# Keeping the 13-slot work pool alive through the attention phase, preloading the Fourier output weights into it, and starting the interleaved output projection earlier

A Trainium2 kernel in Tile, reviewed for correctness before it was run.

## The reference

~~~python
import jax, jax.numpy as jnp
from jax import lax
import numpy as np
D_MODEL = 1024
BATCH = 1
SEQ = 256
DEPTH = 1
DEC_BATCH = 1
DEC_SEQ = 2048
PAST_LEN = 128
GRID_W = 64
WIN_ROWS = 8
WIN_COLS = 16
NA_HEADS = 8
NA_HEAD_DIM = D_MODEL // 16
NA_WIDTH = NA_HEADS * NA_HEAD_DIM
F_GROUPS = 8
F_GROUP_DIM = D_MODEL // 16
F_WIDTH = F_GROUPS * F_GROUP_DIM
MIX_WIDTH = NA_WIDTH + F_WIDTH
IN_WIDTH = 4 * NA_WIDTH + 2 * F_WIDTH
Q_BLOCK_COLS = 16
N_COL_BLOCKS = GRID_W // Q_BLOCK_COLS
K_SLAB_COLS = 2 * Q_BLOCK_COLS
RMS_EPS = 1e-6
NEG_INF = -1e30
kernel_name = 'hybrid_na_fourier_encoder'
def rms_norm(x, g):
    xf = x.astype(jnp.float32)
    inv = lax.rsqrt(jnp.mean(xf * xf, axis=-1, keepdims=True) + RMS_EPS)
    return (xf * inv * g.astype(jnp.float32)).astype(x.dtype)
def _column_geometry():
    q_cols = np.arange(GRID_W).reshape(N_COL_BLOCKS, Q_BLOCK_COLS)
    win_start = np.clip(q_cols - WIN_COLS // 2, 0, GRID_W - WIN_COLS)
    slab_start = np.clip(np.arange(N_COL_BLOCKS) * Q_BLOCK_COLS - WIN_COLS // 2,
                         0, GRID_W - K_SLAB_COLS)
    slab_cols = slab_start[:, None] + np.arange(K_SLAB_COLS)[None, :]
    kc = slab_cols[:, None, :]
    valid = (kc >= win_start[:, :, None]) & (kc < win_start[:, :, None] + WIN_COLS)
    col_off = np.clip(kc - q_cols[:, :, None] + WIN_COLS - 1, 0, 2 * WIN_COLS - 2)
    return slab_cols, valid, col_off
def neighbourhood_attention(q, k, v, rpb):
    b, s, _ = q.shape
    rows = s // GRID_W
    kr = min(WIN_ROWS, rows)
    slab_cols, valid, col_off = _column_geometry()
    to_grid = lambda t: t.reshape(b, rows, GRID_W, NA_HEADS, NA_HEAD_DIM)
    qg, kg, vg = to_grid(q), to_grid(k), to_grid(v)
    bias_table = rpb.astype(jnp.float32)
    scale = NA_HEAD_DIM ** -0.5
    def one_row(r):
        rs = jnp.clip(r - kr // 2, 0, rows - kr)
        q_row = lax.dynamic_index_in_dim(qg, r, axis=1, keepdims=False)
        q_blk = q_row.reshape(b, N_COL_BLOCKS, Q_BLOCK_COLS, NA_HEADS, NA_HEAD_DIM)
        k_slab = lax.dynamic_slice_in_dim(kg, rs, kr, axis=1)[:, :, slab_cols]
        v_slab = lax.dynamic_slice_in_dim(vg, rs, kr, axis=1)[:, :, slab_cols]
        logits = jnp.einsum('bjqhd,bijkhd->bhjqik', q_blk, k_slab).astype(jnp.float32) * scale
        row_off = rs + jnp.arange(kr) - r + WIN_ROWS - 1
        bias = bias_table[:, row_off[None, None, :, None], col_off[:, :, None, :]]
        logits = jnp.where(valid[:, :, None, :], logits + bias, NEG_INF)
        shp = logits.shape
        p = jax.nn.softmax(logits.reshape(shp[:4] + (kr * K_SLAB_COLS,)), axis=-1).reshape(shp)
        out = jnp.einsum('bhjqik,bijkhd->bjqhd', p.astype(v.dtype), v_slab)
        return out.reshape(b, GRID_W, NA_WIDTH)
    out = lax.map(one_row, jnp.arange(rows))
    return jnp.swapaxes(out, 0, 1).reshape(b, s, NA_WIDTH)
def fourier_mix(u, w_f, b_f):
    b, s, _ = u.shape
    ug = u.astype(jnp.float32).reshape(b, s, F_GROUPS, F_GROUP_DIM)
    spec = jnp.fft.fft2(ug, axes=(1, 3), norm='ortho')
    mixed = spec.real.reshape(b, s, F_WIDTH).astype(u.dtype)
    return mixed @ w_f + b_f
def encoder_layer(x, w_in, rpb, w_fourier, b_fourier, g_pre, g_na, g_f, w_out, g_post):
    h = rms_norm(x, g_pre)
    proj = h @ w_in
    q, k, v, z_a, u_f, z_f = jnp.split(
        proj, [NA_WIDTH, 2 * NA_WIDTH, 3 * NA_WIDTH, 4 * NA_WIDTH, 4 * NA_WIDTH + F_WIDTH], axis=-1)
    y_a = neighbourhood_attention(q, k, v, rpb)
    y_f = fourier_mix(u_f, w_fourier, b_fourier)
    mixed = jnp.concatenate([rms_norm(y_a, g_na) * jax.nn.silu(z_a),
                             rms_norm(y_f, g_f) * jax.nn.silu(z_f)], axis=-1)
    out = mixed @ w_out
    return x + rms_norm(out, g_post)
def setup_inputs(seed: int = 0) -> dict:
    key = jax.random.key(seed)
    ks = jax.random.split(key, 12)
    f32 = jnp.float32
    nrm = lambda k, shp: jax.random.normal(k, shp, f32)
    return {
        'x_prompt': nrm(ks[0], (BATCH, SEQ, D_MODEL)),
        'x_sample': nrm(ks[1], (DEC_BATCH, DEC_SEQ, D_MODEL)),
        'w_in': nrm(ks[2], (DEPTH, D_MODEL, IN_WIDTH)) * D_MODEL ** -0.5,
        'rpb': nrm(ks[3], (DEPTH, NA_HEADS, 2 * WIN_ROWS - 1, 2 * WIN_COLS - 1)) * 0.5,
        'w_fourier': nrm(ks[4], (DEPTH, F_WIDTH, F_WIDTH)) * F_WIDTH ** -0.5,
        'b_fourier': nrm(ks[5], (DEPTH, F_WIDTH)) * 0.01,
        'g_pre': 1.0 + 0.1 * nrm(ks[6], (DEPTH, D_MODEL)),
        'g_na': 1.0 + 0.1 * nrm(ks[7], (DEPTH, NA_WIDTH)),
        'g_f': 1.0 + 0.1 * nrm(ks[8], (DEPTH, F_WIDTH)),
        'w_out': nrm(ks[9], (DEPTH, MIX_WIDTH, D_MODEL)) * MIX_WIDTH ** -0.5,
        'g_post': 1.0 + 0.1 * nrm(ks[10], (DEPTH, D_MODEL)),
    }
def reference(x_prompt, x_sample, w_in, rpb, w_fourier, b_fourier, g_pre, g_na, g_f, w_out, g_post):
    y_prompt = x_prompt
    y_sample = x_sample
    for l in range(DEPTH):
        y_prompt = encoder_layer(y_prompt, w_in[l], rpb[l], w_fourier[l], b_fourier[l],
                                 g_pre[l], g_na[l], g_f[l], w_out[l], g_post[l])
        y_sample = encoder_layer(y_sample, w_in[l], rpb[l], w_fourier[l], b_fourier[l],
                                 g_pre[l], g_na[l], g_f[l], w_out[l], g_post[l])
    return (y_prompt, y_sample)
_drawn_inputs = setup_inputs
def setup_inputs(seed=0):
    import zlib
    import numpy as np
    out = dict(_drawn_inputs(seed))
    spreads = {}
    factors = {'b_fourier': 7.811}
    for name, (base, spread) in spreads.items():
        noise = np.random.default_rng([zlib.crc32(name.encode()), seed]).standard_normal(out[name].shape)
        drawn = base * np.exp(spread * noise) if base else spread * noise
        out[name] = __import__('jax').numpy.asarray(drawn.astype(out[name].dtype))
    for name, factor in factors.items():
        out[name] = (out[name] * factor).astype(out[name].dtype)
    return out
~~~

## The kernel before

This version passed the check below.

Parts that the change does not touch are left out, as marked.

~~~python
from collections import deque
from contextlib import ExitStack
import numpy as np
import concourse.bacc as bacc
import concourse.bass as bass
import concourse.tile as tile
from concourse import mybir
from concourse.bass_utils import run_bass_kernel_spmd
F32 = mybir.dt.float32
F32R = mybir.dt.float32r
I32 = mybir.dt.int32
AF = mybir.ActivationFunctionType
ALU = mybir.AluOpType
PSUM = bass.MemoryType.PSUM
DRAM = bass.MemoryType.DRAM
TP, TS = 256, 2048
T = TP + TS
D = 1024
KC = 8
NA = 512
EPS = 1e-6
BIG = 1e30
NCOL = 1154
NG = 13
ORDER = [0, 1, 8, 2, 3, 4, 5, 6, 7]
LAG = 2
FS = 3
YS = 0
FN = 5
YB = 3
FR = 8
FR0 = 7
AS = 8
XP = range(3, 14, 2)
AR = 24
WS0 = 1
PB = 2
WB = 2
EB = 3
MEND = 59
SQ = 288
MJ = 0
SJ = 1
LASTN = 3
TD = 6
MAN = {mybir.EngineType.Activation, mybir.EngineType.DVE, mybir.EngineType.Pool, mybir.EngineType.SP}
def constants():
    c = {}
    c["ident"] = np.eye(128, dtype=np.float32)
    n1 = np.arange(128)
    f1 = np.zeros((128, 128))
# ... lines 52 to 154 left out
def rsqrt_act(nc, pool, dst, ssum, n, scale):
    s = pool.tile([128, n], F32, tag="rs", name="rs")
    nc.vector.tensor_scalar(s, ssum, scale, EPS, ALU.mult, ALU.add)
    y = pool.tile([128, n], F32, tag="ry", name="ry")
    nc.scalar.activation(y, s, AF.Sqrt)
    nc.vector.reciprocal(y, y)
    t = pool.tile([128, n], F32, tag="rt", name="rt")
    newton(nc, y, s, t)
    nc.vector.tensor_tensor(out=dst, in0=y, in1=t, op=ALU.mult)
def mm3(nc, out, lh, ll, rh, rl, first, last):
    nc.tensor.matmul(out, lh, rh, start=first, stop=False)
    nc.tensor.matmul(out, lh, rl, start=False, stop=False)
    nc.tensor.matmul(out, ll, rh, start=False, stop=last)
def build(tc, A, O):
    nc = tc.nc
    es = ExitStack()
    es.enter_context(tc.manual_schedule(engines={mybir.EngineType.PE}))
    cst = es.enter_context(tc.tile_pool(name="cst", bufs=1))
    dr = es.enter_context(tc.tile_pool(name="dr", bufs=1, space=DRAM))
    qD = dr.tile([4, 128, T], F32, name="qD")
    kD = dr.tile([4, 128, T], F32, name="kD")
    vD = dr.tile([2, 36, 32, 512], F32, name="vD")
    zD = dr.tile([2, 512, T], F32, name="zD")
    ZD = dr.tile([128, 16, 512], F32, name="ZD")
    uD = dr.tile([TP, 512], F32, name="uD")
    invD = dr.tile([1, T], F32, name="invD")
    sD = dr.tile([1, T], F32, name="sD")
    oD = dr.tile([T, D], F32, name="oD")
    yD = dr.tile([2, 4, 128, T], F32, name="yD")
    woD = dr.tile([2, 2, 4, 128, D], F32, name="woD")
    ident = cst.tile([128, 128], F32, name="ident")
    ones = cst.tile([128, 1], F32, name="ones")
    nc.vector.memset(ones, 1.0)
    gpre = cst.tile([128, KC], F32, name="gpre")
    gpq = cst.tile([128, KC], F32, name="gpq")
    gmix = cst.tile([128, KC], F32, name="gmix")
    bfs = cst.tile([128, 4], F32, name="bfs")
    invt = cst.tile([128, 18], F32, name="invt")
    invu = cst.tile([128, 16], F32, name="invu")
    invf = cst.tile([128, 18], F32, name="invf")
    inva = cst.tile([128, 18], F32, name="inva")
    dnyq = cst.tile([128, 2], F32, name="dnyq")
    cm = cst.tile([128, 2, 40], F32, name="cm")
    rmask = cst.tile([128, 11], F32, name="rmask")
    pf = ExitStack()
    gp = pf.enter_context(tc.tile_pool(name="gp", bufs=NG))
    ph = ExitStack()
    hp = ph.enter_context(tc.tile_pool(name="hp", bufs=1))
    st = ph.enter_context(tc.tile_pool(name="st", bufs=2))
    ps = es.enter_context(tc.tile_pool(name="ps", bufs=3, space=PSUM))
    mmc = [0]
    def mmt(n):
        x = mmc[0] % 5 > 2
        mmc[0] += 1
        return ps.tile([128, n], F32, tag="t" if x else "a", name="mm", bufs=2 if x else 3)
    hH = hp.tile([128, KC, T], F32R, name="hH")
    hL = hp.tile([128, KC, T], F32R, name="hL")
    raw = hp.tile([128, 2, 2, 512], F32, tag="ib", name="raw")
    def gt(shape, dtype, name):
        return gp.tile(shape, dtype, tag="g", name=name)
    def load(shape, src, name):
        t = gt(shape, F32, name)
        nc.sync.dma_start(t, src)
        return t
    def split(raw, shape, g, eng):
        eng.tensor_tensor(out=raw, in0=raw, in1=g.unsqueeze(2).to_broadcast(shape), op=ALU.mult)
        wh = gt(shape, F32R, "wh")
        nc.scalar.copy(wh, raw)
        wl = gt(shape, F32R, "wl")
        nc.vector.tensor_tensor(out=wl, in0=raw, in1=wh.bitcast(F32), op=ALU.subtract)
        return wh, wl
    US = [128, 2, 512]
    def load_w(name, kp):
        nc.sync.dma_start(raw[:, kp % 2], A[name][kp])
    def w_tiles():
        return gt(US, F32R, "wh"), gt(US, F32R, "wl")
    def fold_u(kp):
        t = gt(US, F32, "uc")
        gj = raw[:, kp % 2].rearrange("p k (g j) -> p k g j", j=64)
        hgs = t.rearrange("p k (h g s) -> p k h g s", h=2, s=32)
        for k in range(2):
            nc.scalar.copy(hgs[:, k, :, :, 0], gj[:, k, :, ::32].rearrange("p g h -> p h g"))
        for h, op in ((0, ALU.add), (1, ALU.subtract)):
            nc.gpsimd.tensor_tensor(out=hgs[:, :, h, :, 1:], in0=gj[:, :, :, 1:32], in1=gj[:, :, :, 63:32:-1], op=op)
        return t
    def split_w(w, kp, ks=range(2), src=None):
        wh, wl = w
# ... lines 242 to 251 left out
    warm = cst.tile([128, 1], F32, name="warm")
# ... lines 253 to 268 left out
    def x_square(c):
        xr = xs[c]
        nc.scalar.activation(xr, xr, AF.Square)
        sq = st.tile([128, 128], F32, tag="sq", name="sq", bufs=4)
        nc.vector.tensor_reduce(out=sq, in_=xr.rearrange("p k t -> p t k"), axis=mybir.AxisListType.X, op=ALU.add)
        return sq
    def v_mm(c, kps):
        if c not in vps:
            vps[c] = ps.tile([128, 512], F32, tag="b", name="pv", bufs=2) if c % 7 > 4 else mmt(512)
# ... lines 278 to 283 left out
    def v_out(c):
        o = st.tile([128, 512], F32, tag="f", name="vo", bufs=3)
        nc.scalar.activation(o, vps.pop(c), AF.Copy, scale=invt[:, c:c + 1])
        nc.sync.dma_start(vD[c % 2, c // 2 * 4:c // 2 * 4 + 4].rearrange("r c e -> (r c) e"), o)
    def stats(c):
        p = ps.tile([128, 2], F32, tag="c", name="pst", bufs=1)
# ... lines 290 to 292 left out
    f1 = st.tile([128, 128], F32, name="f1", bufs=1)
    f1h = st.tile([128, 128], F32R, name="f1h", bufs=1)
    f1l = st.tile([128, 128], F32R, name="f1l", bufs=1)
# ... lines 296 to 301 left out
    load_w("wv", 2)
    xs.append(xload(2))
    split_w(wv[1], 1)
    x_split(1)
    load_w("wv", 3)
    xs.append(xload(3))
    split_w(wv[2], 2)
    x_split(2)
# ... lines 310 to 313 left out
    for c in range(18):
# ... lines 315 to 318 left out
        if c + 4 < 18:
            xs.append(xload(c + 4))
        if c > 2:
            v_mm(c, range(4))
        if c % 2 == 1:
            stats(c - 1)
        if c % 2 == 0 and c > 1:
            v_out(c - 2)
            v_out(c - 1)
        if c == 5:
            for t, n in ((ident, "ident"), (gmix, "gmix"), (bfs, "bf"), (dnyq, "dnyq"), (rmask, "rmask"), (f1, "f1")):
                nc.sync.dma_start(t, A[n])
            nc.sync.dma_start(cm, A["cmask"].rearrange("p (b x) -> p b x", b=2))
# ... lines 332 to 337 left out
        if c in (14, 16):
            uc.append(fold_u(c // 2 - 7))
            load_w("wu", c // 2 - 5)
        if c in (15, 17):
            uw.append(w_tiles())
            split_w(uw[-1], c // 2 - 7, src=uc[-1])
        if c == 17:
            nc.sync.dma_start(invD.rearrange("o (t p) -> p (o t)", p=128), invt)
            nc.sync.dma_start(invu, invD[0:1, TP:].rearrange("o (p n) -> p (o n)", n=16))
    v_out(16)
    v_out(17)
    man.close()
    pend = []
    def u_stage1(n2, uh, ul):
        pz = ps.tile([128, 512], F32, tag="b", name="pz", bufs=2)
        mm3(nc, pz, f1h, f1l, uh, ul, True, True)
        z = st.tile([128, 512], F32, tag="f", name="z", bufs=3)
        nc.vector.tensor_copy(z, pz)
        nc.sync.dma_start(ZD[:, n2, :], z)
    def u_mm(g, p, ks):
        cols = slice(g * 128, g * 128 + 128) if g < 2 else slice(TP + g - 2, T, 16)
        for k in ks:
            wh, wl = uw[k // 2]
            mm3(nc, p, hH[:, k, cols], hL[:, k, cols], wh[:, k % 2, :], wl[:, k % 2, :], k == 0, k == KC - 1)
    def u_out(g, p):
        if pend:
            u_stage1(*pend.pop())
        if g < 2:
            o = st.tile([128, 512], F32, tag="f", name="uo", bufs=3)
            nc.scalar.activation(o, p, AF.Copy, scale=invt[:, g:g + 1])
            nc.sync.dma_start(uD[g * 128:g * 128 + 128, :], o)
            return
        n2 = g - 2
        uh = st.tile([128, 512], F32R, tag="fh", name="uh", bufs=2)
        nc.scalar.activation(uh, p, AF.Copy, scale=invu[:, n2:n2 + 1])
        ul = st.tile([128, 512], F32R, tag="ul", name="ul", bufs=1)
        nc.vector.scalar_tensor_tensor(out=ul, in0=p, scalar=invu[:, n2:n2 + 1], in1=uh.bitcast(F32),
                                       op0=ALU.mult, op1=ALU.subtract)
        pend.append((n2, uh, ul))
    BS = [128, KC, 128]
    uw += [w_tiles() for x in range(2)]
    for gs in (range(4), *((g,) for g in range(4, 14)), range(14, 18)):
        ps_ = [mmt(512) for g in gs]
        for g, p in zip(gs, ps_):
            u_mm(g, p, range(4))
        if gs[0] == 0:
            for x in (2, 3):
                split_w(uw[x], x, src=fold_u(x))
            inv_bc = hp.tile([128, T], F32, tag="ib", name="inv_bc")
            nc.sync.dma_start(inv_bc, pbc(invD[0:1, :]))
        if gs[0] == 14:
            nraw = load(BS, A["wz"][0], "wr")
            nw = split(nraw, BS, gpre, nc.gpsimd)
# ... lines 391 to 393 left out
    CH = [slice(0, 256)] + [slice(TP + 512 * i, TP + 512 * i + 512) for i in range(4)]
    for b in range(16):
# ... lines 396 to 400 left out
        if b % 2 == 0:
            wraw = load([128, D], A["wo"][hf, c], "wr")
        else:
            g = gmix[:, hf * 4 + c:hf * 4 + c + 1]
            oh = gt([128, D], F32R, "wh")
            nc.scalar.activation(oh, wraw, AF.Copy, scale=g)
            ol = gt([128, D], F32R, "wl")
            nc.vector.scalar_tensor_tensor(out=ol, in0=wraw, scalar=g, in1=oh.bitcast(F32), op0=ALU.mult,
                                           op1=ALU.subtract)
            nc.sync.dma_start(woD[hf, 0, c], oh.bitcast(F32))
            nc.sync.dma_start(woD[hf, 1, c], ol.bitcast(F32))
        rows = slice(blk * 128, blk * 128 + 128)
        for cs in CH:
# ... lines 414 to 419 left out
            f = st.tile([128, 512], F32, tag="f", name="f", bufs=3)
# ... lines 421 to 426 left out
            else:
                for i in range(2):
                    half = lambda a: a.rearrange("p (a b r c) -> p a b r c", b=2, r=4, c=32)[:, :, i]
                    nc.vector.tensor_tensor(
                        out=f[:, :n].rearrange("p (a r b c) -> p a r b c", r=4, b=2, c=32)[:, :, :, i],
# ... lines 432 to 453 left out
    kp = es.enter_context(tc.tile_pool(name="kp", bufs=2, side="right"))
    tp = es.enter_context(tc.tile_pool(name="tp", bufs=1, side="right"))
    jl = es.enter_context(tc.tile_pool(name="jl", bufs=3, side="right"))
    pq_ = ExitStack()
    sqp = pq_.enter_context(tc.tile_pool(name="sqp", bufs=1, side="right"))
    sqs = sqp.tile([128, T], F32, name="sqs")
    ab = pf.enter_context(tc.tile_pool(name="ab", bufs=1))
    ptb = [ps.tile([128, 512], F32, tag="t", name="ptb", bufs=2) for i in range(2)]
# ... lines 462 to 464 left out
    sm = pg.enter_context(tc.tile_pool(name="smF", bufs=1))
    f256 = sm.tile([128, 2, 258], F32, name="f256")
    nc.sync.dma_start(f256, A["f256"])
    up = sm.tile([128, 2, 512], F32, name="up")
    nc.sync.dma_start(up, uD.rearrange("(t p) c -> p t c", p=128))
    cs2 = sm.tile([128, 2, 64], F32, name="cs2")
    nc.sync.dma_start(cs2, A["cs"])
    c32 = sm.tile([128, 4, 96], F32, name="c32")
    nc.sync.dma_start(c32, A["c32"])
    wf = sm.tile([128, 4, 512], F32, name="wf")
    nc.sync.dma_start(wf, A["wf"])
    AB = []
    for m in range(2):
        AB.append([ab.tile([128, 2, NCOL], F32R, name=f"ab{x}{m}") for x in "hl"])
    a32 = ab.tile([96, NCOL], F32R, name="a32")
    AC = [[x[:, c % 2] for x in AB[c // 2]] for c in range(4)]
# ... lines 481 to 496 left out
    def stage2(gq, zg, c):
# ... lines 498 to 500 left out
        p = ps.tile([np_, 4, 64], F32, tag="c" if x else "b", name="pab", bufs=1 if x else 2)
# ... lines 502 to 505 left out
        if gq == 0:
            p = ps.tile([np_, 1], F32, tag="a", name="pny")
            dft(p, c, [(zg[0], dnyq[:, m:m + 1])])
            split_ab(c, lambda a: a[:, 1024:1025], p)
        if gq == 2:
            p = ps.tile([np_, 129], F32, tag="a", name="pup")
            dft(p, c, [(up[:, t], f256[:, t, 129 * m:129 * m + 129]) for t in range(2)])
            split_ab(c, lambda a: a[:, 1025:1154], p)
    PQ = []
    w32 = ab.tile([96, 512], F32R, name="w32")
    def pq(m):
        h = gt([128, 2, 512], F32R, "pqh")
        l = gt([128, 2, 512], F32R, "pql")
        for c in range(2):
            p = ps.tile([128, 512], F32, tag="a", name="ppq")
# ... lines 521 to 524 left out
    def pq32():
        p = ps.tile([96, 512], F32, tag="a", name="ppq")
# ... lines 527 to 540 left out
    KQ = T // 4
    def load_k(pr):
        kh = kp.tile([128, T], F32R, tag="kh", name="kh")
        kl = kp.tile([128, T], F32R, tag="kl", name="kl")
# ... lines 545 to 553 left out
    def load_t(pr):
        tt = tp.tile([128, 2, 2, 480], F32, tag="tt", name="tt")
# ... lines 556 to 565 left out
    def get_v(pr, key):
        if (pr, key) not in vmain:
            t = jl.tile([128, 2, 128], F32, tag="vm", name="vm", bufs=6)
# ... lines 569 to 573 left out
    def units_of(pr):
        units = []
        for rb in ORDER:
# ... lines 577 to 586 left out
            for b in range(2):
                units.append((g, b))
        return units
    def prep(g):
        rb, pr = g["rb"], g["pr"]
        cs = slice(pr * 128, pr * 128 + 128)
        ts = slice(rb * 256, rb * 256 + 256)
        qh = jl.tile([128, 256], F32R, tag="qh", name="qh", bufs=3)
        ql = jl.tile([128, 256], F32R, tag="ql", name="ql", bufs=3)
# ... lines 596 to 598 left out
        ve = jl.tile([88, 2, 128], F32, tag="ve", name="ve", bufs=3)
# ... lines 600 to 603 left out
        za = jl.tile([128, 256], F32, tag="za", name="za", bufs=3)
# ... lines 605 to 610 left out
    U = [units_of(pr) for pr in range(4)]
# ... lines 612 to 617 left out
    tin = tp.tile([128, 2, 2, 440], F32, tag="ti", name="ti")
    for d, x in jobs:
        nc.sync.dma_start(d, x)
    for b in range(2):
        for h in range(2):
            mask_t(ttn, b, h)
            mask_i(tin, ttn, b, h)
    prep(U[0][0][0])
    prep(U[0][2][0])
    split_q(U[0][0][0])
    pg = ExitStack()
    sm = pg.enter_context(tc.tile_pool(name="smY", bufs=2))
    sqy = pq_.enter_context(tc.tile_pool(name="sqy", bufs=1, side="right"))
    m0 = sm.tile([128, 1], F32, name="m0", bufs=1)
    y0 = sqy.tile([128, 2, 4, 128], F32, name="y0")
    fn = []
    for e in range(4):
        Y = sqy.tile([128, T], F32, tag="Y", name="Y", bufs=1)
        for ti in (2, 0, 1):
            n = 386 if ti == 2 else 384
            cs = slice(384 * ti, 384 * ti + n)
            p1 = ps.tile([128, 512], F32, tag="a", name="py1")
            p2 = ps.tile([128, 512], F32, tag="b", name="py2", bufs=2)
            es_ = slice(e * 128, e * 128 + 128)
            for m, p in ((0, p1), (1, p2)):
                if m == 0:
                    nc.tensor.matmul(p[:, :n], w32[:, es_], a32[:, cs], start=True, stop=False)
                for c in range(2):
                    mm3(nc, p[:, :n], PQ[m][0][:, c, es_], PQ[m][1][:, c, es_],
                        AB[m][0][:, c, cs], AB[m][1][:, c, cs], m == 1 and c == 0, c == 1)
            t1 = sm.tile([128, 386], F32, tag="t1", name="t1", bufs=3)
            nc.scalar.activation(t1[:, :n], p1[:, :n], AF.Identity, bias=bfs[:, e:e + 1])
            if e == 0 and ti == 2:
                nc.scalar.activation(m0, t1[:, 0:1], AF.Exp, scale=0.0)
            def comb(out, sl, op, view=None):
# ... lines 653 to 659 left out
            l0 = 1 if ti else 0
            Y3 = Y[:, TP:].rearrange("p (k l) -> p k l", l=128)
            comb(Y3[:, k20:k20 + nk, l0:64], slice(0, nk * 64), ALU.subtract, lambda a: v3(a)[:, :, l0:64])
            kend = 15 - k20 - nk
            comb(Y3[:, 15 - k20:kend if kend >= 0 else None:-1, 127:64:-1], slice(0, nk * 64), ALU.add,
                 lambda a: v3(a)[:, :, 1:64])
            Yt = Y[:, TP:].rearrange("p (k l) -> p k l", l=64)
            col = lambda a: a.rearrange("p (k l) -> p k l", l=64)[:, :, 0:1]
            if ti == 0:
# ... lines 669 to 674 left out
            else:
                comb(Yt[:, 9:17:2, 0:1], slice(0, 256), ALU.subtract, col)
                comb(Yt[:, 23:15:-2, 0:1], slice(0, 256), ALU.add, col)
                comb(Y[:, TP + 1024:TP + 1025], slice(256, 257), ALU.subtract)
                comb(Y[:, 0:129], slice(257, 386), ALU.subtract)
                comb(Y[:, 255:128:-1], slice(258, 385), ALU.add)
                nc.sync.dma_start(yD[1, e, :, :TP], Y[:, :TP])
            if e == 3 and ti == 2:
                sq = sm.tile([128, SQ], F32, tag="sqf", name="sqf", bufs=2)
                nc.scalar.activation(sq[:, :TP], Y[:, :TP], AF.Square)
                nc.vector.tensor_tensor(out=sqs[:, :TP], in0=sqs[:, :TP], in1=sq[:, :TP], op=ALU.add)
                nc.gpsimd.tensor_tensor(out=y0[:, 0, 3], in0=Y[:, :128], in1=y0[:, 1, 3], op=ALU.mult)
            if e == 2 and ti == 2:
                nc.sync.dma_start(y0[:, 0, :3], yD[1, :3, :, :128].rearrange("c p t -> p c t"))
                nc.sync.dma_start(y0[:, 1], zD[0, :, :128].rearrange("(c p) t -> p c t", p=128))
            if e == 2 and ti == 0:
                nc.gpsimd.tensor_tensor(out=y0[:, 0, :3], in0=y0[:, 0, :3], in1=y0[:, 1, :3], op=ALU.mult)
            if e == 3 and ti == 1:
                p = ps.tile([128, 18], F32, tag="c", name="pfn", bufs=1)
                for t in range(2):
                    nc.tensor.matmul(p[:, t:t + 1], sqs[:, t * 128:t * 128 + 128], ones, start=True, stop=True)
                fn.append(p)
        if e < 3:
            nc.sync.dma_start(yD[1, e, :, TP:], Y[:, TP:])
        for i in range(T // SQ):
            ts = slice(i * SQ, i * SQ + SQ)
            if e == 0:
                nc.scalar.activation(sqs[:, ts], Y[:, ts], AF.Square)
            elif e < 3:
                sq = sm.tile([128, SQ], F32, tag="sqf", name="sqf", bufs=2)
                nc.scalar.activation(sq, Y[:, ts], AF.Square)
                (nc.vector if e == 2 and i % 2 else nc.gpsimd).tensor_tensor(out=sqs[:, ts], in0=sqs[:, ts], in1=sq,
                                                                             op=ALU.add)
    pg.close()
    pf.close()
    order = ExitStack()
    order.enter_context(tc.manual_schedule(engines=MAN))
    pt = ExitStack()
    jp = pt.enter_context(tc.tile_pool(name="jp", bufs=2))
    sm = pt.enter_context(tc.tile_pool(name="smA", bufs=2))
    ysq = sm.tile([128, T], F32, name="ysq", bufs=1)
    wo1 = [sm.tile([128, 2, 4, 512], F32R, tag=f"wo{n}", name="wo1", bufs=1) for n in range(2)]
    ox = []
    def ox_alloc():
        n = len(ox)
        ox.append(sm.tile([128, 4, D], F32, tag=f"wo{n}", name="ox", bufs=1))
    def wo_rhs(half, x, c, n):
        return wo1[n][:, x, c] if half else WO[x][:, c, n * 512:n * 512 + 512]
    gpb = sm.tile([128, D], F32, name="gpb", bufs=1)
    def f_norm(j):
        if j == 0:
            fn.append(ps.tile([128, 18], F32, tag="a", name="pfn", bufs=3))
        for t in range(2 + 4 * j, 6 + 4 * j):
            nc.tensor.matmul(fn[0][:, t:t + 1], sqs[:, t * 128:t * 128 + 128], ones, start=True, stop=True)
        if j == 3:
            rsq_ops(invf[:, 2:], fn[0][:, 2:18], 16, 1.0 / 512, None)
    tiles = [{"t": t, "half": 1} for t in range(18)]
    tiles += [{"t": 2 * rb + j, "half": 0} for rb in ORDER for j in range(2)]
    for a, b in zip(tiles, tiles[1:]):
        a["next"], b["prev"] = b, a
    for j, d in enumerate(tiles[18:]):
        d["j"] = j
    def ys_load(d):
        t, half = d["t"], d["half"]
        ts = slice(t * 128, t * 128 + 128)
        n = 4 if half else 3
        if half and t == 0:
            d["raw"], d["z"] = y0[:, 0], y0[:, 1]
            return
        d["raw"] = sm.tile([128, 4, 128], F32, tag="yr", name="yr")
        nc.sync.dma_start(d["raw"][:, :n], yD[half, :n, :, ts].rearrange("c p t -> p c t"))
        if half:
            d["z"] = sm.tile([128, 4, 128], F32, tag="yz", name="yz", bufs=1)
            nc.sync.dma_start(d["z"], zD[0, :, ts].rearrange("(c p) t -> p c t", p=128))
    def ys_mul(d):
        if d["half"] and d["t"]:
            nc.gpsimd.tensor_tensor(out=d["raw"], in0=d["raw"], in1=d["z"], op=ALU.mult)
    def ys_split(d):
        n = 4 if d["half"] else 3
        h = sm.tile([128, 4, 128], F32R, tag="yh", name="yh")
        l = sm.tile([128, 4, 128], F32R, tag="yl", name="yl")
# ... lines 756 to 760 left out
    def ys_last(d):
        h, l, src = d["h"], d["l"], d["last"]
        nc.scalar.copy(h[:, 3], src)
        nc.vector.tensor_tensor(out=l[:, 3], in0=src, in1=h[:, 3].bitcast(F32), op=ALU.subtract)
    def of_load(d):
        t = d["t"]
        d["of"] = ox[0][:, d["j"] % 4]
        nc.sync.dma_start(d["of"], oD[t * 128:t * 128 + 128, :])
    def xt_load(d):
        t = d["t"]
        d["xt"] = ox[1][:, d["j"] % 4]
        nc.sync.dma_start(d["xt"], A["xn"][t * 128:t * 128 + 128, :])
    def f_evac(d, n, p):
        t = d["t"]
        if n == 0:
            d["o"] = sm.tile([128, D], F32, tag="xt", name="ofs")
        o = d["o"]
        ns = slice(n * 512, n * 512 + 512)
        if n:
            nc.scalar.activation(o[:, ns], p, AF.Copy, scale=invf[:, t:t + 1])
            nc.sync.dma_start(oD[t * 128:t * 128 + 128, :], o)
        else:
            nc.vector.tensor_scalar(o[:, ns], p, invf[:, t:t + 1], None, ALU.mult)
    def a_norm(rb):
        p = ps.tile([128, 128], F32, tag="c", name="pna", bufs=1)
        for j in range(2):
            t = 2 * rb + j
            nc.tensor.matmul(p[:, j:j + 1], ysq[:, t * 128:t * 128 + 128], ones, start=True, stop=True)
        rsq_ops(inva[:, 2 * rb:2 * rb + 2], p[:, :2], 2, 1.0 / 512, None)
        dq.append(lambda: normed.add(rb))
    def a_evac(d, n, p):
        t = d["t"]
        tr = slice(t * 128, t * 128 + 128)
        if n == 0:
            d["sa"] = sm.tile([128, 4], F32, tag="sa", name="sa")
        of, xt, sa = d["of"], d["xt"], d["sa"]
        ns = slice(n * 512, n * 512 + 512)
        nc.vector.scalar_tensor_tensor(out=of[:, ns], in0=p, scalar=inva[:, t:t + 1], in1=of[:, ns],
                                       op0=ALU.mult, op1=ALU.add)
        jk = sm.tile([128, 512], F32, tag="jk", name="jk", bufs=1)
        nc.scalar.activation(jk, of[:, ns], AF.Square, accum_out=sa[:, n:n + 1])
        nc.gpsimd.tensor_tensor(out=of[:, ns], in0=of[:, ns], in1=gpb[:, ns], op=ALU.mult)
        if n == 0:
            d["open"] = True
            if "next" in d:
                dq.append(lambda: nc.vector.tensor_scalar(sa[:, 2:3], sa[:, 0:1], 1.0 / D, EPS, ALU.mult, ALU.add))
        else:
            rsq_ops(sa[:, 3:4], sa[:, 1:2], 1, 1.0 / D, sa[:, 2:3])
            for x in range(2):
                dq.append(lambda x=x: a_out(d, x))
    def last_piece(d):
        t = d["t"]
        tr = slice(t * 128, t * 128 + 128)
        of, xt, sa = d["of"], d["xt"], d["sa"]
        V = nc.vector
        for q in range(2):
            p = ps.tile([128, 256], F32, tag="a", name="pl", bufs=3)
            ns = slice(512 + q * 256, 768 + q * 256)
            for j in range(12):
                c, x = divmod(j, 3)
                nc.tensor.matmul(p, (d["l"] if x == 2 else d["h"])[:, c], WO[x == 1][:, c, ns], start=j == 0,
                                 stop=j == 11)
            if q == 0:
# ... lines 824 to 827 left out
            jk = sm.tile([128, 512], F32, tag="jk", name="jk", bufs=1)
# ... lines 829 to 834 left out
        r = sm.tile([128, 4], F32, tag="sr", name="sr", bufs=1)
# ... lines 836 to 866 left out
    def rsq_ops(dst, ssum, n, scale, add):
        V = nc.vector
        c = {}
        def half_step(k):
# ... lines 871 to 880 left out
            else:
                o = dst if k == 4 else sm.tile([128, n], F32, tag="dy%d" % n, name="dy")
                V.tensor_tensor(out=o, in0=y, in1=t, op=ALU.mult)
                c["y"] = o
        def sqrt():
            c["t"] = sm.tile([128, n], F32, tag="dt%d" % n, name="dt")
            c["y"] = sm.tile([128, n], F32, tag="di%d" % n, name="dr")
            c["s"] = sm.tile([128, n], F32, tag="ds%d" % n, name="ds")
# ... lines 889 to 893 left out
        if done[0]:
            if n == 1:
                dq.append(sqrt)
            else:
                sqrt()
            dq.append(lambda: V.reciprocal(c["y"], c["y"]))
            for k in (0, 2, 4) if n == 1 else (0, 1, 2, 4):
                dq.append(lambda k=k: half_step(k))
            return
        def first():
            c["s"] = sm.tile([128, n], F32, tag="ds%d" % n, name="ds")
            c["i"] = sm.tile([128, n], I32, tag="di%d" % n, name="di")
            c["t"] = sm.tile([128, n], F32, tag="dt%d" % n, name="dt")
# ... lines 907 to 911 left out
        if n == 1:
            dq.append(first)
        else:
            first()
        dq.append(lambda: V.tensor_scalar(c["i"], c["s"].bitcast(I32), 1, None, ALU.logical_shift_right))
        dq.append(lambda: V.tensor_scalar(c["i"], c["i"], -1, 0x5F3759DF, ALU.mult, ALU.add))
        for r in range(3):
            for k in (0, 2, 3 + (r == 2)) if n == 1 else (0, 1, 2, 3 + (r == 2)):
                dq.append(lambda k=k: half_step(k))
    def fill(k):
        while k > 0:
            if not cur:
                if not fq:
                    return
                d, n = fq[0]
                if n == 0 and not d["half"] and "last" not in d:
                    return
                fq.popleft()
                e = d.get("next")
                if n == 1 and e:
                    if not man[0]:
                        dstep()
                    if not e["half"]:
                        while "open" in d["prev"].get("prev", d):
                            dstep()
                        if d["half"]:
                            late.extend((e, e["next"]))
                            ox_alloc()
                            for x in late:
                                of_load(x)
                        elif "next" in e:
                            of_load(e["next"])
                            xt_load(e["next"])
                x = done[0] and n
                cur.append([d, n, 0, ps.tile([128, 512], F32, tag="a" if x else "b", name="po", bufs=3 if x else 2)])
            d, n, j, p = cur[0]
            half, t = d["half"], d["t"]
            e = d.get("next")
            if n == 0 and j == MJ and e:
                ys_mul(e)
                if "next" in e:
                    ys_load(e["next"])
            if n == 1 and j == SJ and e:
                ys_split(e)
            ns = slice(n * 512, n * 512 + 512)
            c, x = divmod(j, 3)
            lh = d["l"] if x == 2 else d["h"]
            nc.tensor.matmul(p, lh[:, c], wo_rhs(half, int(x == 1), c, n), start=j == 0, stop=j == 11)
            k -= 1
            cur[0][2] += 1
            if j == 11:
                cur.pop()
                if late:
                    ox_alloc()
                while late:
                    xt_load(late.pop(0))
                while not half and t // 2 not in normed:
                    if not dq:
                        a_norm(an.popleft()[0])
                    dstep()
                if man[0]:
                    if n:
                        while len(dq) > 2:
                            dstep(1)
                    else:
                        dstep(TD)
                (f_evac if half else a_evac)(d, n, p)
                if man[0] and n:
                    dstep(1)
    cnt = [0]
    def scores(u):
# ... lines 983 to 986 left out
        sp = [ps.tile([128, 440], F32, tag="a", name="s", bufs=3) for h in range(2)]
        for x in range(3):
            q = g["ql" if x == 2 else "qh"]
            for h in range(2):
                hs = slice(64 * h, 64 * h + 64)
                nc.tensor.matmul(sp[h][:, :n], q[hs, 128 * b:128 * b + 128],
                                 kk[x == 1][hs, g["k0"]:g["k0"] + nr, 24 * b:24 * b + 40],
                                 start=x == 0, stop=x == 2)
        w = jp.tile([128, 2, 440], F32, tag="w", name="w", bufs=WB)
        m = jp.tile([128, 8], F32, tag="m", name="m", bufs=4)
# ... lines 997 to 1004 left out
    def soft(u):
# ... lines 1006 to 1009 left out
        e = jp.tile([128, 2, 440], F32, tag="e", name="e", bufs=EB)
# ... lines 1011 to 1026 left out
    def transp(u):
        ch = chunks(u["g"])
        n = len(ch) * 128
        o = jp.tile([128, 2, 512], F32, tag="pt", name="pt", bufs=PB)
        for h in range(2):
            for j, (c0, nk, v) in enumerate(ch):
                nc.tensor.transpose(ptb[h][:nk, j * 128:j * 128 + 128], u["e"][:, h, c0:c0 + nk], ident)
            if h == 0 or (u["pr"] == 3 and u["b"] == 0):
                nc.scalar.copy(o[:, h, :n], ptb[h][:, :n])
            else:
# ... lines 1037 to 1039 left out
    def pv(u):
        g, b, pr = u["g"], u["b"], u["pr"]
        p = ps.tile([128, 128], F32, tag="c", name="pv", bufs=1)
        ch = chunks(g)
        for j, (c0, nk, v) in enumerate(ch):
            for h in range(2):
                hs = slice(64 * h, 64 * h + 64)
                nc.tensor.matmul(p[hs, :], v[:nk, b, hs], u["pt"][:nk, h, j * 128:j * 128 + 128],
                                 start=j == 0, stop=j == len(ch) - 1)
        rb = g["rb"]
        r3 = lambda a: a.rearrange("p (r c) -> p r c", c=64)[:, :, 32 * b:32 * b + 32]
        ts = slice(rb * 256, rb * 256 + 256)
        p3 = p.rearrange("p (r c) -> p r c", c=32)[:, :, ::-1]
        if b == 0:
            g["y"] = jp.tile([128, 256], F32, tag="y", name="y", bufs=YB)
# ... lines 1055 to 1059 left out
        else:
            sq = jp.tile([128, 4, 32], F32, tag="sqa", name="sqa", bufs=2)
            nc.scalar.activation(sq, p3, AF.Square)
            nc.gpsimd.tensor_tensor(out=r3(ysq[:, ts]), in0=r3(ysq[:, ts]), in1=sq, op=ALU.add)
        if b == 1:
            if pr < 3:
                nc.sync.dma_start(yD[0, pr, :, ts], g["y"])
            else:
                for d in tiles[18:]:
                    if d["t"] // 2 == rb:
                        d["last"] = g["y"][:, (d["t"] % 2) * 128:(d["t"] % 2) * 128 + 128]
                        if "h" in d:
                            ys_last(d)
                an.append((rb, s))
    UU = [dict(pr=pr, g=g, b=b) for pr in range(4) for g, b in U[pr]]
    NU = len(UU) // 4
    WO = []
    KK = {0: knext}
    TT, TI = {0: ttn}, {0: tin}
    sq3 = pq_.enter_context(tc.tile_pool(name="sq3", bufs=1, side="right")).tile([128, T], F32, name="sq3")
    for s in range(len(UU) + LAG + 2):
        pr, i = divmod(s, NU)
        if s == 0:
            for c in range(4):
                for x in range(2):
                    nc.sync.dma_start(wo1[0][:, x, c].bitcast(F32), woD[1, x, c, :, :512])
        if s < len(UU) and UU[s]["b"] == 0 and s + 4 < len(UU):
            prep(UU[s + 4]["g"])
        if s < len(UU) and UU[s]["b"] == 1 and s + 1 < len(UU):
            split_q(UU[s + 1]["g"])
        if pr < 3:
            if i == 3:
                KK[pr + 1] = load_k(pr + 1)
# ... lines 1093 to 1095 left out
                split_k(KK[pr + 1], i - 8)
            if i == 7:
                TT[pr + 1], tjobs = load_t(pr + 1)
                nc.sync.dma_start(*tjobs[0])
        if s == 1:
            ys_load(tiles[1])
            for c in range(4):
                for x in range(2):
                    nc.sync.dma_start(wo1[1][:, x, c].bitcast(F32), woD[1, x, c, :, 512:])
        if s == 2:
            nc.sync.dma_start(yD[1, 3, :, TP:], Y[:, TP:])
        if s == 0:
            ys_load(tiles[0])
        if s == MEND:
            order.close()
        if s == NU:
            nc.sync.dma_start(gpb, pbc(A["gpost"]))
        if s == 3 * NU - 8:
            wp = pt.enter_context(tc.tile_pool(name="wp", bufs=1, side="right"))
            WO.extend(wp.tile([128, 4, D], F32R, name="w0%d" % x) for x in range(2))
        if 3 * NU - 8 <= s < 3 * NU:
            y = s - 3 * NU + 8
            nc.sync.dma_start(WO[y % 2][:, y // 2].bitcast(F32), woD[0, y % 2, y // 2])
        if s < len(UU):
            scores(UU[s])
        else:
            done[0] = True
        if s == len(UU):
            nc.scalar.activation(warm, UU[-1]["m"][:, 2:3], AF.Sqrt)
        if 0 < s <= len(UU):
            soft(UU[s - 1])
        if s == YS + 1:
            ys_split(tiles[0])
            rsq_ops(invf[:, :2], fn.pop()[:, :2], 2, 1.0 / 512, None)
        if pr == 0 and FN - 4 <= i < FN - 1:
            ts = slice(TP + (i + 4 - FN) * 683, min(TP + (i + 5 - FN) * 683, T))
            nc.scalar.activation(sq3[:, ts], Y[:, ts], AF.Square)
        if pr == 0 and FN - 3 <= i < FN:
            ts = slice(TP + (i + 3 - FN) * 683, min(TP + (i + 4 - FN) * 683, T))
            nc.vector.tensor_tensor(out=sqs[:, ts], in0=sqs[:, ts], in1=sq3[:, ts], op=ALU.add)
        if pr == 0 and FN <= i < FN + 4:
            f_norm(i - FN)
        nf = 0
        if s >= FS:
            nf = (FR if s % 3 else FR0) if s < 3 * NU + AS else AR
            fill(nf // 2)
        if an and an[0][1] < s:
            a_norm(an.popleft()[0])
        j = s - LAG
        if 0 <= j < len(UU):
            transp(UU[j])
        fill(nf - nf // 2)
        j = s - LAG - 1
# ... lines 1149 to 1155 left out
        if 0 < pr < 4 and i in (1, 2, 3, 4):
            if i == 1:
                TI[pr] = tp.tile([128, 2, 2, 440], F32, tag="ti", name="ti")
# ... lines 1159 to 1171 left out
def kernel(**inputs):
    arrays = {**layout({k: np.asarray(v) for k, v in inputs.items()}), **constants()}
    nc = bacc.Bacc("TRN2", target_bir_lowering=False, num_devices=1, dynamic_dma_scratch_size=1024)
    A = {k: nc.dram_tensor(k, v.shape, mybir.dt.from_np(v.dtype), kind="ExternalInput").ap()
         for k, v in arrays.items()}
    O = {"yo": nc.dram_tensor("yo", (T, D), F32, kind="ExternalOutput").ap()}
# ... lines 1178 to 1183 left out
~~~

## The change

The `gp` pool now lives for the whole kernel. The Fourier-half weights `wo1` can therefore be loaded before the Y phase, and the `of`, `xt` and `ofs` tiles share its slots instead of having their own storage in `smA`. With the weights already resident, the filler matmuls start at step 1 (`FS = 1`), giving the tensor engine work in the first attention steps. `Y` is double-buffered, with `sq3` reusing a slot of that tag. The inverse norms reach `invD` by a PE transpose and row-shaped stores instead of an element-wise scattered DMA.

~~~diff
--- before.py
+++ after.py
@@ -23,9 +23,9 @@
 NCOL = 1154
 NG = 13
 ORDER = [0, 1, 8, 2, 3, 4, 5, 6, 7]
 LAG = 2
-FS = 3
+FS = 1
 YS = 0
 FN = 5
 YB = 3
 FR = 8
@@ -196,9 +196,9 @@
     dnyq = cst.tile([128, 2], F32, name="dnyq")
     cm = cst.tile([128, 2, 40], F32, name="cm")
     rmask = cst.tile([128, 11], F32, name="rmask")
     pf = ExitStack()
-    gp = pf.enter_context(tc.tile_pool(name="gp", bufs=NG))
+    gp = es.enter_context(tc.tile_pool(name="gp", bufs=NG))
     ph = ExitStack()
     hp = ph.enter_context(tc.tile_pool(name="hp", bufs=1))
     st = ph.enter_context(tc.tile_pool(name="st", bufs=2))
     ps = es.enter_context(tc.tile_pool(name="ps", bufs=3, space=PSUM))
@@ -340,11 +340,8 @@
             load_w("wu", c // 2 - 5)
         if c in (15, 17):
             uw.append(w_tiles())
             split_w(uw[-1], c // 2 - 7, src=uc[-1])
-        if c == 17:
-            nc.sync.dma_start(invD.rearrange("o (t p) -> p (o t)", p=128), invt)
-            nc.sync.dma_start(invu, invD[0:1, TP:].rearrange("o (p n) -> p (o n)", n=16))
     v_out(16)
     v_out(17)
     man.close()
     pend = []
@@ -380,8 +377,14 @@
         ps_ = [mmt(512) for g in gs]
         for g, p in zip(gs, ps_):
             u_mm(g, p, range(4))
         if gs[0] == 0:
+            p18 = ps.tile([18, 128], F32, tag="c", name="p18", bufs=1)
+            nc.tensor.transpose(p18, invt, ident)
+            t18 = st.tile([18, 128], F32, name="t18", bufs=1)
+            nc.vector.tensor_copy(t18, p18)
+            nc.sync.dma_start(invD.rearrange("o (t p) -> (o t) p", p=128), t18)
+            nc.sync.dma_start(invu, invD[0:1, TP:].rearrange("o (p n) -> p (o n)", n=16))
             for x in (2, 3):
                 split_w(uw[x], x, src=fold_u(x))
             inv_bc = hp.tile([128, T], F32, tag="ib", name="inv_bc")
             nc.sync.dma_start(inv_bc, pbc(invD[0:1, :]))
@@ -623,17 +626,23 @@
             mask_t(ttn, b, h)
             mask_i(tin, ttn, b, h)
     prep(U[0][0][0])
     prep(U[0][2][0])
+    wo1 = [[gt([128, 2, 512], F32R, "wo1") for c in range(4)] for n in range(2)]
+    for n in range(2):
+        for c in range(4):
+            nc.sync.dma_start(wo1[n][c].bitcast(F32),
+                              woD[1, :, c, :, n * 512:n * 512 + 512].rearrange("x p d -> p x d"))
+    prep(U[0][4][0])
     split_q(U[0][0][0])
     pg = ExitStack()
     sm = pg.enter_context(tc.tile_pool(name="smY", bufs=2))
     sqy = pq_.enter_context(tc.tile_pool(name="sqy", bufs=1, side="right"))
     m0 = sm.tile([128, 1], F32, name="m0", bufs=1)
     y0 = sqy.tile([128, 2, 4, 128], F32, name="y0")
     fn = []
     for e in range(4):
-        Y = sqy.tile([128, T], F32, tag="Y", name="Y", bufs=1)
+        Y = sqy.tile([128, T], F32, tag="Y", name="Y", bufs=2)
         for ti in (2, 0, 1):
             n = 386 if ti == 2 else 384
             cs = slice(384 * ti, 384 * ti + n)
             p1 = ps.tile([128, 512], F32, tag="a", name="py1")
@@ -712,15 +721,10 @@
     pt = ExitStack()
     jp = pt.enter_context(tc.tile_pool(name="jp", bufs=2))
     sm = pt.enter_context(tc.tile_pool(name="smA", bufs=2))
     ysq = sm.tile([128, T], F32, name="ysq", bufs=1)
-    wo1 = [sm.tile([128, 2, 4, 512], F32R, tag=f"wo{n}", name="wo1", bufs=1) for n in range(2)]
-    ox = []
-    def ox_alloc():
-        n = len(ox)
-        ox.append(sm.tile([128, 4, D], F32, tag=f"wo{n}", name="ox", bufs=1))
     def wo_rhs(half, x, c, n):
-        return wo1[n][:, x, c] if half else WO[x][:, c, n * 512:n * 512 + 512]
+        return wo1[n][c][:, x] if half else WO[x][:, c, n * 512:n * 512 + 512]
     gpb = sm.tile([128, D], F32, name="gpb", bufs=1)
     def f_norm(j):
         if j == 0:
             fn.append(ps.tile([128, 18], F32, tag="a", name="pfn", bufs=3))
@@ -763,18 +767,18 @@
         nc.scalar.copy(h[:, 3], src)
         nc.vector.tensor_tensor(out=l[:, 3], in0=src, in1=h[:, 3].bitcast(F32), op=ALU.subtract)
     def of_load(d):
         t = d["t"]
-        d["of"] = ox[0][:, d["j"] % 4]
+        d["of"] = gt([128, D], F32, "of")
         nc.sync.dma_start(d["of"], oD[t * 128:t * 128 + 128, :])
     def xt_load(d):
         t = d["t"]
-        d["xt"] = ox[1][:, d["j"] % 4]
+        d["xt"] = gt([128, D], F32, "xt")
         nc.sync.dma_start(d["xt"], A["xn"][t * 128:t * 128 + 128, :])
     def f_evac(d, n, p):
         t = d["t"]
         if n == 0:
-            d["o"] = sm.tile([128, D], F32, tag="xt", name="ofs")
+            d["o"] = gt([128, D], F32, "ofs")
         o = d["o"]
         ns = slice(n * 512, n * 512 + 512)
         if n:
             nc.scalar.activation(o[:, ns], p, AF.Copy, scale=invf[:, t:t + 1])
@@ -935,9 +939,8 @@
                         while "open" in d["prev"].get("prev", d):
                             dstep()
                         if d["half"]:
                             late.extend((e, e["next"]))
-                            ox_alloc()
                             for x in late:
                                 of_load(x)
                         elif "next" in e:
                             of_load(e["next"])
@@ -960,10 +963,8 @@
             k -= 1
             cur[0][2] += 1
             if j == 11:
                 cur.pop()
-                if late:
-                    ox_alloc()
                 while late:
                     xt_load(late.pop(0))
                 while not half and t // 2 not in normed:
                     if not dq:
@@ -1075,16 +1076,12 @@
     NU = len(UU) // 4
     WO = []
     KK = {0: knext}
     TT, TI = {0: ttn}, {0: tin}
-    sq3 = pq_.enter_context(tc.tile_pool(name="sq3", bufs=1, side="right")).tile([128, T], F32, name="sq3")
+    sq3 = sqy.tile([128, T], F32, tag="Y", name="sq3", bufs=2)
     for s in range(len(UU) + LAG + 2):
         pr, i = divmod(s, NU)
-        if s == 0:
-            for c in range(4):
-                for x in range(2):
-                    nc.sync.dma_start(wo1[0][:, x, c].bitcast(F32), woD[1, x, c, :, :512])
-        if s < len(UU) and UU[s]["b"] == 0 and s + 4 < len(UU):
+        if 0 < s < len(UU) and UU[s]["b"] == 0 and s + 4 < len(UU):
             prep(UU[s + 4]["g"])
         if s < len(UU) and UU[s]["b"] == 1 and s + 1 < len(UU):
             split_q(UU[s + 1]["g"])
         if pr < 3:
@@ -1098,11 +1095,8 @@
                 TT[pr + 1], tjobs = load_t(pr + 1)
                 nc.sync.dma_start(*tjobs[0])
         if s == 1:
             ys_load(tiles[1])
-            for c in range(4):
-                for x in range(2):
-                    nc.sync.dma_start(wo1[1][:, x, c].bitcast(F32), woD[1, x, c, :, 512:])
         if s == 2:
             nc.sync.dma_start(yD[1, 3, :, TP:], Y[:, TP:])
         if s == 0:
             ys_load(tiles[0])
~~~

## The check

The check is the build for the chip, then a run in the instruction-level simulator with its race detector on. The run must end, and the outputs must be finite and agree with the reference within bounds. The ways it can end:

A. it passes
B. a data race: two accesses to the same memory (SBUF, PSUM or DRAM) that nothing orders, a PSUM bank conflict among them
C. a semaphore race: a wait that different increments can meet, or an increment or clear that is not ordered with a wait and can change what the wait sees
D. deadlock or hang: instructions wait on each other for ever, whether the build finds the cycle, the simulator stops, or the run times out
E. NaN or inf turns up in an output or on the way
F. wrong values: finite, but they differ from the reference by more than the check allows
G. a read of memory that was never written or still holds another tile's data, or an access out of bounds
H. the build refuses the kernel: no space, an operand or instruction that the hardware rules do not allow, or a check of the builder such as low-precision accumulation
I. the chip stops the program with an error

## The review, before the run

**Earlier fill start (`FS = 1`), least trusted.** `fill` consumes data that the step loop produces at fixed values of `s`, and only `FS` moved.

*`yD`.*
- At s = 1, `fill(4)` opens `tiles[0]`, n = 0. With `MJ = 0`, its first matmul runs `ys_mul(e)` and then `ys_load(e["next"])`, which is `tiles[2]`.
- That tile has t = 2 and half = 1, so the DMA reads `yD[1, :4, :, 256:384]`, channel block 3 included.
- Blocks 0 to 2 past `TP` are stored by `if e < 3: nc.sync.dma_start(yD[1, e, :, TP:], Y[:, TP:])`.
- Block 3 past `TP = 256` is stored only by `if s == 2: nc.sync.dma_start(yD[1, 3, :, TP:], Y[:, TP:])`.
- With `FS = 3` the load was traced at s = 3, after that store. Now it is traced at s = 1, before it.
- Tile keeps the program order of two conflicting accesses, so the store waits for the load. The load fetches DRAM that nothing has written.
- `raw[:, 3]` of tile 2 then goes through `ys_mul`, `ys_split`, the `po` matmuls, `oD` and `a_evac` to the output.

*`invf`.*
- `f_norm(3)` runs at i = 8. It queues 2 + 3·4 = 14 `dq` entries, and only the last writes `invf[:, 2:]`.
- Fill counts from s = 1 are 8, 8, 7, 8, 8, 7, 8, 8, cumulatively 62 at s = 8.
- Tile 2, n = 0 ends at matmul 60, in the second `fill` of s = 8. Before the change it ended at s = 10.
- Between `f_norm(3)` and that `f_evac` the visible code offers at most `dstep(TD)`, six entries, plus anything hidden in `transp`. `f_evac` has no guard for `invf`.
- Tile 0 is also tight. Its 14 entries are queued at s = 1 and it is evacuated in the first fill of s = 2.

**Other items at s = 1.** `ys_load(tiles[1])` and `ys_split(tiles[0])` are both traced before the fill. `yr` (two slots) and `yz` (one slot) are sufficient.

**Slots of `gp`.**
- Y phase: 4 PQ tiles and 8 `wo1` tiles make 12 of 13.
- Fourier half: 8 `wo1` tiles plus a few `ofs`. At the switch, 2 `of` are added, then 2 `xt`, while `wo1[0]` is already free.
- Attention half: at most four tiles' pairs are live, bounded by the `"open"` loop, so 8 slots. No slot cycle was found.

**`wo1` layout.** `woD[1, :, c, :, …]` rearranged `x p d -> p x d` matches `[128, 2, 512]`, and `wo1[n][c][:, x]` selects the same data as before. The `woD` stores precede the loads in program order.

**`Y` and `sq3`.** Two slots: e = 2 and e = 3 use both, and `sq3` takes the slot of e = 2, whose readers are all traced earlier. `Y` of e = 3 keeps the other. Safe.

**`prep(U[0][4][0])`.** Three preps were already live before the first `scores`, and the three-deep tags suffice. `0 < s` prevents a second call.

**`invD` path.** `invt` [128, 18] transposes to `p18` [18, 128], F32 on both sides. The "c" bank is free after `stats(16)`. `(o t) p` matches the readers, and `invu` is loaded before the first `u_out` that uses it.

**Space.** In the first phase `hp` (156,672 B) and `gp` (53,248 B), with the visible `st` and `cst` tiles, leave about 900 B per partition, and `t18` takes 512. In attention, `gp` adds 53,248 B and 40,960 B leave `smA`, a net 12,288 B against about 22 KB free. Both fit unless omitted lines hold more.

**Order and races.** Tile tracks the DRAM and SBUF accesses, so no unordered pair appears. The fault is that program order itself is wrong.

**Symptom.** The never-written part of `yD` reads as NaN, so the expected symptom is a non-finite value on the way to the rows of tile 2. A direct report of an unwritten read is the close alternative.

Chances: A 5, B 2, C 1, D 4, E 47, F 4, G 31, H 5, I 1.

Forecast: E

## The result

The version produced NaN or inf.

~~~text
NonfiniteError: yD_71 has 16384 nan elements, 25%
~~~

## The repair

A later version passed the same check. Against the failing version:

~~~diff
--- before.py
+++ after.py
@@ -18,21 +18,21 @@
 D = 1024
 KC = 8
 NA = 512
 EPS = 1e-6
 BIG = 1e30
 NCOL = 1154
 NG = 13
 ORDER = [0, 1, 8, 2, 3, 4, 5, 6, 7]
 LAG = 2
-FS = 1
+FS = 2
 YS = 0
-FN = 5
+FN = 4
 YB = 3
 FR = 8
 FR0 = 7
 AS = 8
 XP = range(3, 14, 2)
 AR = 24
 WS0 = 1
 PB = 2
 WB = 2
@@ -1090,19 +1090,19 @@
             if i in (3, 5):
                 fetch_k(KK[pr + 1], pr + 1, (i - 3) // 2)
             if i in (8, 9, 10, 11):
                 split_k(KK[pr + 1], i - 8)
             if i == 7:
                 TT[pr + 1], tjobs = load_t(pr + 1)
                 nc.sync.dma_start(*tjobs[0])
         if s == 1:
             ys_load(tiles[1])
-        if s == 2:
+        if s == 0:
             nc.sync.dma_start(yD[1, 3, :, TP:], Y[:, TP:])
         if s == 0:
             ys_load(tiles[0])
         if s == MEND:
             order.close()
         if s == NU:
             nc.sync.dma_start(gpb, pbc(A["gpost"]))
         if s == 3 * NU - 8:
             wp = pt.enter_context(tc.tile_pool(name="wp", bufs=1, side="right"))
~~~

## Which parts matter

Each of these was run through the same check:

- only the part of the repair at lines 27 to 29 (from `FS = 1`) of the failing version: passed the check
- only the part of the repair at lines 1099 to 1099 (from `if s == 2:`) of the failing version: read memory that it had not written, or went out of bounds ("RuntimeError: Attempt to read data for sbuf tensor invf_82 (id: 14) accessed memory that's uninitialized")

## Why

**The fault.** `FS = 1` starts the filler matmuls at s = 1, but the last piece of `yD[1]` is still stored at s = 2 in code order:

`if s == 2:` / `nc.sync.dma_start(yD[1, 3, :, TP:], Y[:, TP:])`

**Order of events.**
- At s = 1, `nf` is `FR` = 8, so `fill(4)` opens `tiles[0]` with n = 0, j = 0.
- `MJ = 0`, so that trip runs `ys_mul(e)` for `tiles[1]` and `ys_load(e["next"])` for `tiles[2]`.
- `tiles[2]` has t = 2 and half = 1. Its load reads `yD[1, :4, :, 256:384]`.
- Blocks 0 to 2 past `TP` = 256 were stored in the e loop under `if e < 3:`. Block 3 past `TP` has only the s == 2 store.
- The load is traced before that store. Dependency tracking can only make the store wait for the load, so the load fetches a block nobody has written.

**The arithmetic of the message.** The load covers 4 · 128 · 128 = 65,536 elements. One block is 128 · 128 = 16,384, which is 25%. This matches "yD_71 has 16384 nan elements, 25%". `tiles[1]`, loaded at the same s, covers columns 128 to 255. The `[:TP]` store in the e loop had already written those. The next such load, for `tiles[3]`, needs matmul 25. The fill has reached only 8 at the end of s = 1 and 16 at the end of s = 2.

**A second fault behind it.** With only the store moved, and `FS = 1` and `FN = 5` kept, the run stopped on an uninitialised read of `invf_82`. `f_evac` reads `invf[:, t:t + 1]` and has no guard for it. `rsq_ops` queues 14 steps, and only the last one writes `invf`. Two reads are suspect:

| Read | steps queued | failing version | passing version before | full repair |
|---|---|---|---|---|
| tile 0, `invf[:, :2]` | s = 1 | first fill of s = 2 | second fill of s = 4 | second fill of s = 3 |
| tile 2, `invf[:, 2:]` | `f_norm(3)`, s = FN + 3 | s = 8, queued at 8 | s = 10, queued at 8 | s = 9, queued at 7 |

Tile 0 comes first in code order. The message names no columns, and some lines that may drain the queue are left out, so the evidence does not settle which read was reported.

**The repair.**
- Lines 27 to 29 (`FS = 2`, `FN = 4`) passed alone. `FS = 2` cures the `yD` fault: the s == 2 store stands earlier in the trip than the first `fill`, so the load now waits for written data. It also gives the `invf` steps more time.
- `FN = 4` brings `f_norm(3)` forward one step and restores the two-step distance for tile 2. Whether it is needed beside `FS = 2` is not run.
- Moving the store to s == 0 cures the `yD` read at its source, and its run went on to a different error. It is not enough alone, because `invf` remains, and it is not needed beside lines 27 to 29. There it adds margin.

None of this merely silences the check: each changed line moves a write earlier or a read later in code order. The longer `gp` life, the `wo1` layout, double-buffered `Y`, `sq3` and the `invD` transpose are unchanged in the run that passed, so none of them fails the check by itself.

## On a chip

By the code, yes: the load of `tiles[2]` is placed before the only store of that block. The chip would multiply whatever bytes lay in that DRAM scratch into 128 token rows, and an early `invf` read would scale rows by stale SBUF contents. No page or run shows what those bytes would hold, so the output could be finite but wrong rather than NaN.

## The review in hindsight

The review was right in letter and cause. The deciding step was following the prefetch two tiles ahead: "its first matmul runs `ys_mul(e)` and then `ys_load(e["next"])`, which is `tiles[2]`", and then asking which line stores channel block 3 past `TP`. It placed that store at s = 2 and the load at s = 1, which is the tool's 25%.

It then did not stop at the first fault. It counted matmuls against queued steps and said of `invf` that "`f_evac` has no guard". The run with only the store moved failed on `invf`, so that warning was borne out, though which of its two candidate tiles was hit remains open.

It weighed an uninitialised-read report (31) against NaN (47). Both forms occurred: NaN for the DRAM block here, the uninitialised-read error for the SBUF tensor in the part run. No real flaw shows in the steps that carried the forecast.

## What to carry to other kernels

When a constant moves the start of a consumer inside a stepped loop, list everything the consumer touches, prefetches two items ahead included, and compare each with the fixed step at which its producer is traced. Automatic dependency tracking follows program order. It cannot rescue a read written before its store.

Work that is queued and drained a few steps at a time needs the same count: steps queued against steps drained before the read. Fixing the first report may only uncover the next, as the store move alone did here.
